# A change to a kernel

A Trainium2 kernel in raw Bass. Each change is traced through the code before it is run; then its result is given, and at the end why.

## The inputs

From the reference program:

~~~python
D_MODEL = 1024
BATCH = 1
SEQ = 256
DEPTH = 2
DEC_BATCH = 1
DEC_SEQ = 64
PAST_LEN = 256
CHUNK = 64
QBLOCK = 128
D_FF = 2816
FFN_RES_WEIGHT = 0.5
MLA_HEADS = 8
Q_LORA = 384
KV_LORA = 256
QK_NOPE = 64
QK_ROPE = 32
V_DIM = 64
MLA_WIDTH = MLA_HEADS * V_DIM
MLA_SCALE = (QK_NOPE + QK_ROPE) ** -0.5
ROPE_BASE = 10000.0
HG_HEADS = 4
HG_DK = 128
HG_DV = 128
HG_KWIDTH = HG_HEADS * HG_DK
HG_WIDTH = HG_HEADS * HG_DV
MIX_WIDTH = MLA_WIDTH + HG_WIDTH
IN_SPLITS = (Q_LORA, Q_LORA + KV_LORA, Q_LORA + KV_LORA + QK_ROPE,
             Q_LORA + KV_LORA + QK_ROPE + HG_KWIDTH,
             Q_LORA + KV_LORA + QK_ROPE + 2 * HG_KWIDTH,
             Q_LORA + KV_LORA + QK_ROPE + 2 * HG_KWIDTH + HG_WIDTH)
IN_COLS = Q_LORA + KV_LORA + QK_ROPE + 2 * HG_KWIDTH + 2 * HG_WIDTH
NORM_EPS = 1e-6
NEG_INF = -1e30
kernel_name = 'hymba_mla_hgrn2_macaron_stream'
_drawn_inputs = setup_inputs
def setup_inputs(seed: int = 0) -> dict:
    key = jax.random.key(seed)
    ks = jax.random.split(key, 19)
    def nrm(k, shape, scale):
        return jax.random.normal(k, shape, jnp.float32) * scale
    def gain(k, shape):
        return 1.0 + 0.05 * jax.random.normal(k, shape, jnp.float32)
    return {
        'x_prompt': nrm(ks[0], (BATCH, SEQ, D_MODEL), 1.0),
        'x_sample': nrm(ks[1], (DEC_BATCH, DEC_SEQ, D_MODEL), 1.0),
        'cache_mla_latent': nrm(ks[2], (DEPTH, DEC_BATCH, PAST_LEN, KV_LORA), 1.0),
        'cache_mla_krope': nrm(ks[3], (DEPTH, DEC_BATCH, PAST_LEN, QK_ROPE), 1.0),
        'state_hgrn': nrm(ks[4], (DEPTH, DEC_BATCH, HG_HEADS, HG_DK, HG_DV), 0.3),
        'norm_gains': gain(ks[5], (DEPTH, 6, D_MODEL)),
        'ffa_w_gu': nrm(ks[6], (DEPTH, D_MODEL, 2 * D_FF), D_MODEL ** -0.5),
        'ffa_w_down': nrm(ks[7], (DEPTH, D_FF, D_MODEL), D_FF ** -0.5),
        'ffb_w_gu': nrm(ks[8], (DEPTH, D_MODEL, 2 * D_FF), D_MODEL ** -0.5),
        'ffb_w_down': nrm(ks[9], (DEPTH, D_FF, D_MODEL), D_FF ** -0.5),
        'w_in': nrm(ks[10], (DEPTH, D_MODEL, IN_COLS), D_MODEL ** -0.5),
        'q_norm_gain': gain(ks[11], (DEPTH, Q_LORA)),
        'w_uq': nrm(ks[12], (DEPTH, Q_LORA, MLA_HEADS * (QK_NOPE + QK_ROPE)), Q_LORA ** -0.5),
        'kv_norm_gain': gain(ks[13], (DEPTH, KV_LORA)),
        'w_ukv': nrm(ks[14], (DEPTH, KV_LORA, MLA_HEADS * (QK_NOPE + V_DIM)), KV_LORA ** -0.5),
        'mla_out_gain': gain(ks[15], (DEPTH, MLA_WIDTH)),
        'hg_lb_logits': nrm(ks[16], (DEPTH, HG_KWIDTH), 0.5),
        'hg_norm_gain': gain(ks[17], (DEPTH, HG_DV)),
        'w_out': nrm(ks[18], (DEPTH, MIX_WIDTH, D_MODEL), MIX_WIDTH ** -0.5),
    }
def setup_inputs(seed=0):
    import zlib
    import numpy as np
    out = dict(_drawn_inputs(seed))
    spreads = {}
    factors = {}
    for name, (base, spread) in spreads.items():
        noise = np.random.default_rng([zlib.crc32(name.encode()), seed]).standard_normal(out[name].shape)
        drawn = base * np.exp(spread * noise) if base else spread * noise
        out[name] = jnp.asarray(drawn.astype(out[name].dtype))
    for name, factor in factors.items():
        out[name] = (out[name] * factor).astype(out[name].dtype)
    return out
~~~

## The kernel

This version passes the check below. Parts that the changes do not touch are left out, as marked.

~~~python
import concourse.bass as bass
from concourse import mybir
from contextlib import ExitStack
P = 128
D = 1024
DK = D // P
# ... lines 7 to 12 stand in the diff
FT = FF // P
HALF = FT // 2
H = 8
NOPE, ROPE, VD = 64, 32, 64
QK = NOPE + ROPE
SCALE = QK ** -0.5
HG = 4
EPS = 1e-6
CQ, CKV = 3, 2
GU_A, DOWN_A, MIX, GU_B, DOWN_B = 0, FT, FT + 2 * DK, 58, 58 + FT
SLOTS = 2 * (FT + 2 * DK) + 20
SLOT = 2048
DOWN_W = HALF * P
S_IN, S_UQ, S_KN, S_V, S_IN2, S_OUT = 0, 6, 8, 9, 10, 16
MIX_SLOTS = 20
MIX_WIDTH = [SLOT] * 6 + [1536] * 2 + [1024] * 2 + [SLOT] * 5 + [1024] + [SLOT] * 4
M_CQ, M_CKV, M_KR, M_KRS, M_HF, M_HQ, M_HI, M_HG, M_END = 0, 3, 5, 6, 7, 11, 15, 19, 23
M_FIRST = 12
G_NORM, G_Q, G_KV, G_MLA, G_HG, G_LB, G_OML, G_END = 0, 48, 51, 53, 57, 58, 62, 66
# ... lines 32 to 36 left out
VBLK = [(0, 128), (128, 128), (256, 64), (320, 128), (448, 128)]
KBLK = {0: [(0, 0)], 1: [(0, 0), (1, 128)], 2: [(2, 0), (3, 64), (4, 192)]}
HBLK = [(0, 128), (128, 128), (256, 64)]
# ... lines 40 to 45 stand in the diff
    pre = [("m", m) for m in range(M_FIRST)] + [("uq", j) for j in range(8)] + [("kn", j) for j in range(8)] \
        + [("v", b) for b in range(5)]
    for n, job in enumerate(pre):
# ... lines 49 to 60 left out
JOBS = _jobs()
NJ = len(JOBS)
JOB = {job: q for q, (job, _, _) in enumerate(JOBS)}
BANK = {job: bank for job, bank, _ in JOBS}
# ... lines 65 to 69 left out
FFN_SLOTS = SLOTS - MIX_SLOTS
def _ffn_slot(n):
    return n if n < MIX else n - MIX_SLOTS
# ... lines 73 to 82 left out
def trunk(nc, x_in, gains_in, cos_in, sin_in, ident_in, mask_in, wgu_in, wdn_in, wmix_in, latc_in, krc_in, s0_in,
# ... lines 84 to 95 left out
    def new(name, shape, dt=f32):
        t = at(name, shape, dt, top[0])
        top[0] += start[name][1]
        return t
# ... lines 100 to 106 left out
    h_hi, h_lo = new("h_hi", [P, DK, T], f32r), new("h_lo", [P, DK, T], f32r)
    raw = [new(f"raw{i}", [P, SLOT]) for i in range(2)]
    w_hi = [new(f"w_hi{i}", [P, SLOT], f32r) for i in range(2)]
    w_lo = [new(f"w_lo{i}", [P, SLOT], f32r) for i in range(2)]
    cos, sin = new("cos", [P, T]), new("sin", [P, T])
    ident, ones = new("ident", [P, P]), new("ones", [P, P])
    mask = new("mask", [P, NLEV, 64], u8)
    row_ind, neg = new("row_ind", [1, P]), new("neg", [1, 64])
    g_all, g = new("g_all", [P, L + 1, G_END]), new("g", [P, G_END])
    g_next = new("g_next", [P, DK])
    logit, e_logit = new("logit", [P, L, HG]), new("e_logit", [P, L, HG])
# ... lines 118 to 124 stand in the diff
    krr = new("krr", [P, T])
    mx, nmx, rs, rinv = (new(n, [P, 3, H]) for n in ("mx", "nmx", "rs", "rinv"))
    ss, sv, rn = (new(n, [P, 3]) for n in ("ss", "sv", "rn"))
    minus_half, eps = new("minus_half", [P, 3]), new("eps", [P, 1])
# ... lines 129 to 155 left out
    (mask_raw,), _ = over(start["y"][0], ("mask_raw", [P, NLEV, 64], f32))
# ... lines 157 to 159 left out
    with ctx:
        bank = [ctx.enter_context(nc.psum_tensor(f"bank{i}", [P, 512], f32)) for i in range(8)]
        sem = {}
        def S(name):
            if name not in sem:
                sem[name] = ctx.enter_context(nc.semaphore(name))
# ... lines 166 to 173 stand in the diff
                     "pt_ready pv_done rinv_ready o_evac o_ss_ready o_var_ready o_rn_ready o_att_ready "
                     "tri_zero level_done level_evac hq_up hk_up tot_up hg_silu o_sq_ready o_std_ready "
                     "o_r_ready o_t_ready o_g_ready mix_hi_ready mix_ready latc_ready krc_ready s0_ready side_out "
                     "state_out y_out lb_exp eps_ready mask_ready unread").split():
            S(name)
        block = ctx.enter_context(nc.Block())
        def nth(l, per_layer, n):
            return l * per_layer + n
# ... lines 182 to 187 left out
        def done(eng, l, job):
            eng.wait_ge(S("job_done"), nth(l, NJ, JOB[job] + 1))
        @block.sync
        def _(sp):
# ... lines 192 to 198 stand in the diff
                sp.wait_ge(S("split_done"), nth(l, SLOTS, n + 1))
                sp.dma_start(dst, src).then_inc(S(f"raw_ready{par}"), 16)
            def load_ffn(l, f, c0):
                with sp.Fori(0, FT // 2) as i:
# ... lines 203 to 209 left out
            with sp.Fori(0, L) as l:
                load_ffn(l, 0, GU_A)
                for s in range(MIX_SLOTS):
# ... lines 213 to 217 left out
                    if s == S_IN2 + 1:
                        done(sp, l, ("uq", 7))
                        sp.dma_start(s0[:, :, :], s0_in[l, :, :, :]).then_inc(S("s0_ready"), 16)
                        sp.wait_ge(S("lat_ready"), nth(l, CKV, CKV))
                        sp.dma_start(lat_out[l, :, :, :], lat[:, :, 0:T]).then_inc(S("side_out"), 16)
                        sp.wait_ge(S("krr_ready"), nth(l, 1, 1))
                        sp.dma_start(kr_out[l, :, :], krr[0:ROPE, :]).then_inc(S("side_out"), 16)
                    if s == MIX_SLOTS - 1:
                        emptied(sp, l, ("st", 2))
                        sp.dma_start(st_out[l, 0, :, :, :], s2[:, :, :]).then_inc(S("state_out"), 16)
                        sp.dma_start(st_out[l, 1, :, :, :], s_smp[:, :, :]).then_inc(S("state_out"), 16)
# ... lines 229 to 235 stand in the diff
            sp.wait_ge(S("y_out"), 16 * DK)
            sp.wait_ge(S("side_out"), 32 * L)
            sp.wait_ge(S("state_out"), 32 * L)
        @block.tensor
        def _(pe):
            def split3(out, w, blk, m_w, rhs_hi, rhs_lo, first, last):
                hi, lo = w_hi[w][:, blk:blk + m_w], w_lo[w][:, blk:blk + m_w]
                nc.tensor.matmul(out, hi, rhs_hi, start=first, stop=False)
                nc.tensor.matmul(out, hi, rhs_lo, start=False, stop=False)
# ... lines 245 to 273 stand in the diff
                    slot(l, c + s)
                    if s == 0:
                        pe.wait_ge(S("y_evac"), free)
                    for kk in range(HALF):
                        k = s * HALF + kk
                        if chunkwise:
                            pe.wait_ge(S("a_lo_ready"), nth(l, 2 * FT, f * FT + k + 3))
                        last = split3(out, s, kk * P, P, a_hi[:, k, :], a_lo[:, k, :], k == 0, k == FT - 1)
# ... lines 282 to 289 stand in the diff
                with pe.Fori(0, 3) as i:
                    for e in range(2):
                        down_chunk(l, f, i * 4 + (c0 + 2 + 2 * e), 1 - e, l * (3 * DK) + (i * 2 + (b * DK + 2 + e)),
                                   False)
                down_chunk(l, f, c0 + 14, 1, nth(l, 3 * DK, b * DK + 8), False)
                y_sum(l, b)
            def begin(l, job):
# ... lines 297 to 311 stand in the diff
                if n >= 2:
                    pe.wait_ge(S("exp_ready"), nth(l, NG, n - 1))
                for i, h in enumerate(heads):
                    out = bank[2 + n % 2][0:nq, i * nk:(i + 1) * nk]
                    last = nc.tensor.matmul(out, q_h[:, h, q0:q0 + nq], k_h[:, h, k0:k0 + nk], start=True,
                                            stop=qt == 2)
                    if qt < 2:
                        last = nc.tensor.matmul(out[:, nk - 64:nk], row_ind[:, :], neg[:, :], start=False, stop=True)
                last.then_inc(S("score_done"), 1)
            def prob_transposes(l, n):
# ... lines 322 to 327 left out
                for i, h in enumerate(heads):
                    for b, off in KBLK[qt]:
                        kb = VBLK[b][1]
                        last = nc.tensor.transpose(bank[4][0:kb, c:c + nq],
# ... lines 332 to 350 left out
            def level(l, v):
# ... lines 352 to 361 left out
                for b, (t0, nt) in enumerate(HBLK):
                    if half == 64 and b == 2:
                        continue
                    for h in range(HG):
# ... lines 366 to 374 left out
                        last = nc.tensor.matmul(out, hk[:, h, t0:t0 + nt], q, start=True, stop=True)
                last.then_inc(S("level_done"), 1)
            def head_transposes(l, job, src):
                t0, nt = HBLK[job[1]]
                e, n = _emptied(_before(job))
                wait_apart(pe, f"job_evac_{e}", nth(l, N_EVAC[e], n))
                out = bank[BANK[job]]
                for h in range(HG):
# ... lines 383 to 394 stand in the diff
                                .then_inc(S("c_sum_done"), 1)
                        if m == M_HF:
                            pe.wait_ge(S("c_acc_ready"), nth(l, 5, 5))
                            nc.tensor.matmul(bank[5][:, 0:T], ones[:, :], c_acc[:, 1, :], start=True, stop=True)\
                                .then_inc(S("c_sum_done"), 1)
                for j in range(8):
# ... lines 401 to 406 left out
                    for k in range(CQ):
                        last = split3(out, w, ((j % 4) * CQ + k) * P, P, cq_hi[:, k, :], cq_lo[:, k, :], k == 0,
# ... lines 409 to 477 left out
                for c in range(4):
                    out = begin(l, ("at", c))
                    for q0, nq, _, _ in QT:
                        qt = q0 // P
                        last = nc.tensor.transpose(out[:, q0:q0 + nq], o_att[0:nq, qt, c * P:(c + 1) * P],
# ... lines 483 to 489 left out
                for j in range(DK):
# ... lines 491 to 493 left out
                    pe.wait_ge(S("y_evac"), nth(l, 3 * DK, DK + j + 1))
                    for k in range(DK):
# ... lines 496 to 500 left out
                        last = split3(bank[4 + j % 2][:, 0:T], n % 2, ((j % 2) * DK + k) * P, P, mix_hi[:, k, :],
                                      mix_lo[:, k, :], k == 0, k == DK - 1)
# ... lines 503 to 509 stand in the diff
                mixer(l)
                gate_up_phase(l, 1, GU_B)
# ... lines 512 to 521 stand in the diff
                elif mixer_slot < S_OUT:
                    done(act, l, _last_job(mixer_slot))
                else:
                    act.wait_ge(S("out_done"), nth(l, DK, 2 * (mixer_slot - S_OUT) + 2))
            def w_high(l, n, par, w, mixer_slot=None, after_mixer=0):
                act.wait_ge(S(f"raw_ready{par}"), nth(l, 8 * SLOTS, (n - par) * 8 + 16))
                slot_free(l, n - after_mixer if mixer_slot is None else n, mixer_slot)
                nc.scalar.activation(w_hi[par][:, 0:w], raw[par][:, 0:w], ACT.Copy).then_inc(S("hi_ready"), 1)
            def silu(t, e):
                act.wait_ge(S("gs_ready"), t + 1)
                act.wait_ge(S("a_ready"), t + 1)
# ... lines 533 to 564 stand in the diff
                with act.Fori(1, HALF) as i:
                    for e in range(2):
                        w_high(l, i * 2 + (c0 + e + 1), 1 - e, SLOT, None, am)
                        silu(l * (2 * FT) + (i * 2 + (tb + e - 1)), 1 - e)
            def down_phase(l, f, c0, after):
                b, am = 2 * f, MIX_SLOTS * f
                w_high(l, c0 + 1, 1, DOWN_W, None, am)
                silu(nth(l, 2 * FT, f * FT + FT - 1), 1)
                w_high(l, c0 + 2, 0, DOWN_W, None, am)
                with act.Fori(0, 3) as i:
# ... lines 575 to 584 stand in the diff
                n = s + 1
                w_high(l, MIX + n, n % 2, MIX_WIDTH[n] if n < MIX_SLOTS else SLOT, n - 2 if n >= 2 else None)
            def c_square(l, j):
                act.wait_ge(S("job_evac_dve"), nth(l, N_EVAC["dve"], _emptied(("m", j))[1]))
                if j >= 2:
                    act.wait_ge(S("c_acc_ready"), nth(l, 5, j - 1))
                nc.scalar.activation(c_sq[:, j % 2, :], c32[:, j, :], ACT.Square).then_inc(S("c_sq_ready"), 1)
            def c_root(l, i):
                act.wait_ge(S("c_sum_done"), nth(l, 2, i + 1))
                nc.scalar.activation(c_std[:, i, :], bank[6 - i][:, 0:T], ACT.Sqrt, bias=eps[:, 0:1],
                                     scale=1.0 / (P * (CKV if i else CQ))).then_inc(S("c_std_ready"), 1)
# ... lines 596 to 602 left out
            def exps(l, n):
# ... lines 604 to 608 left out
                for i, h in enumerate(heads):
                    last = nc.scalar.activation(prob[0:nq, n % 2, i * nk:(i + 1) * nk],
                                                bank[2 + n % 2][0:nq, i * nk:(i + 1) * nk], ACT.Exp,
                                                bias=nmx[0:nq, qt, h:h + 1], scale=SCALE,
                                                accum_out=rs[0:nq, qt, h:h + 1])
                last.then_inc(S("exp_ready"), 1)
# ... lines 615 to 619 left out
            def evac(l, job, dst, src):
                done(act, l, job)
                nc.scalar.activation(dst, src, ACT.Copy).then_inc(S("job_evac_act"), 1)
# ... lines 623 to 629 stand in the diff
                    if n in (1, 2):
                        c_square(l, 2 * n - 2)
                        c_square(l, 2 * n - 1)
                    if n == 3:
                        c_square(l, 4)
                        c_root(l, 0)
                        for k in range(CQ):
                            nc.scalar.activation(cq_hi[:, k, :], c32[:, k, :], ACT.Copy,
                                                 scale=g[:, G_Q + k:G_Q + k + 1]).then_inc(S("cq_hi_ready"), 1)
# ... lines 639 to 681 left out
                for c in range(4):
                    done(act, l, ("at", c))
                    nc.scalar.activation(mix_hi[:, c, :], bank[BANK["at", c]][:, 0:T], ACT.Copy,
                                         scale=g[:, G_MLA + c:G_MLA + c + 1]).then_inc(S("mix_hi_ready"), 1)
                for h in range(HG):
                    job = ("hs", h)
                    done(act, l, job)
                    nc.scalar.activation(o_std[:, h, :], bank[BANK[job]][:, 0:T], ACT.Sqrt, bias=eps[:, 0:1],
                                         scale=1.0 / P).then_inc(S("job_evac_act"), 1)
                for h in range(HG):
                    act.wait_ge(S("o_g_ready"), nth(l, HG, h + 1))
                    nc.scalar.activation(mix_hi[:, 4 + h, :], o_hg[:, h, :], ACT.Copy).then_inc(S("mix_hi_ready"), 1)
                for j in range(DK):
# ... lines 695 to 711 stand in the diff
                mixer(l)
                gate_up_phase(l, 1, GU_B)
                down_phase(l, 1, DOWN_B, SLOT)
                boundary(l, 2, g_next)
        @block.vector
        def _(dve):
            def w_low(l, n, par, w):
                dve.wait_ge(S("hi_ready"), nth(l, SLOTS, n + 1))
                nc.vector.tensor_tensor(w_lo[par][:, 0:w], raw[par][:, 0:w], w_hi[par][:, 0:w].bitcast(f32),
                                        ALU.subtract).then_inc(S("split_done"), 1)
            def hidden_evac(t, e, used):
# ... lines 723 to 727 left out
                nc.vector.tensor_tensor(scr[:, 2 + e, :], bank[2 * e + 1][:, 0:T], rstd[:, :], ALU.mult)\
                    .then_inc(S("gu_evac"), 1)
            def hidden_split(t, e, dst_hi, dst_lo):
                dve.wait_ge(S("a_ready"), t + 3)
                nc.vector.tensor_scalar(dst_hi, scr[:, 6 + e, :], 1.0, None, ALU.mult).then_inc(S("a_hi_ready"), 1)
# ... lines 733 to 765 stand in the diff
                hidden_split(nth(l, 2 * FT, tb), 0, a_hi[:, 0, :], a_lo[:, 0, :])
                with dve.Fori(1, HALF) as i:
# ... lines 768 to 784 left out
            def mix_low(l, s):
                n = s + 1
                w_low(l, MIX + n, n % 2, MIX_WIDTH[n] if n < MIX_SLOTS else SLOT)
# ... lines 788 to 808 left out
                nc.vector.tensor_tensor(dst, src, factor, ALU.mult).then_inc(S("job_evac_dve"), 1)
# ... lines 810 to 880 left out
            def queries_up(l, v):
# ... lines 882 to 887 left out
                half = LEVELS[v - 1]
# ... lines 889 to 900 left out
                else:
# ... lines 902 to 904 left out
                    nc.vector.tensor_tensor(q, q, first.unsqueeze(3).broadcast_to([P, HG, 2, half]), ALU.mult)\
                        .then_inc(S("hq_up"), 1)
# ... lines 907 to 916 stand in the diff
                mix_low(l, 2)
                m_evac(l, 4)
# ... lines 919 to 922 left out
                nc.vector.reciprocal(r_q[:, :], c_std[:, 0, :]).then_inc(S("cr_ready"), 1)
# ... lines 924 to 1026 left out
                    nc.vector.tensor_copy(o_hg[:, h, :], bank[BANK[job]][:, 0:T]).then_inc(S("job_evac_dve"), 1)
# ... lines 1028 to 1033 left out
                for h in range(HG):
                    dve.wait_ge(S("job_evac_act"), nth(l, N_EVAC["act"], _emptied(("hs", h))[1]))
                    nc.vector.reciprocal(o_std[:, h, :], o_std[:, h, :]).then_inc(S("o_r_ready"), 1)
                    dve.wait_ge(S("o_r_ready"), nth(l, HG, h + 1))
                    nc.vector.scalar_tensor_tensor(o_hg[:, h, :], o_hg[:, h, :], g[:, G_HG:G_HG + 1], o_std[:, h, :],
                                                   ALU.mult, ALU.mult).then_inc(S("o_t_ready"), 1)
                for h in range(HG):
                    dve.wait_ge(S("mix_hi_ready"), nth(l, DK, 4 + h + 1))
                    nc.vector.tensor_tensor(mix_lo[:, 4 + h, :], o_hg[:, h, :], mix_hi[:, 4 + h, :].bitcast(f32),
# ... lines 1043 to 1049 stand in the diff
            dve.tensor_tensor(lmax[:, :], logit[:, 0, :], logit[:, 1, :], ALU.max).then_inc(S("lb_step"), 1)
            dve.wait_ge(S("lb_step"), 1)
# ... lines 1052 to 1057 stand in the diff
            dve.wait_ge(S("lb_step"), 3)
            dve.reciprocal(lsum[:, :], lsum[:, :]).then_inc(S("lb_step"), 1)
            dve.wait_ge(S("lb_step"), 4)
            dve.tensor_tensor(e_logit[:, :, :], e_logit[:, :, :], lsum[:, :].unsqueeze(1).broadcast_to([P, L, HG]),
                              ALU.mult).then_inc(S("lb_step"), 1)
            dve.wait_ge(S("lb_step"), 5)
            dve.tensor_tensor(cum[:, :, :], e_logit[:, :, :], e_logit[:, 0, :].unsqueeze(1).broadcast_to([P, L, HG]),
                              ALU.add).then_inc(S("lb_step"), 1)
            dve.wait_ge(S("lb_step"), 6)
            dve.tensor_tensor(g_all[:, 1, G_LB:G_OML], cum[:, 1, :], e_logit[:, 0, :], ALU.subtract)
            dve.tensor_tensor(g_all[:, 0, G_LB:G_OML], e_logit[:, 0, :], e_logit[:, 0, :], ALU.subtract)\
                .then_inc(S("lb_step"), 1)
            dve.wait_ge(S("lb_step"), 7)
            dve.tensor_scalar(g_all[:, 0:L, G_OML:G_END], g_all[:, 0:L, G_LB:G_OML], -1.0, 1.0, ALU.mult, ALU.add)
            for n in (1, 5):
# ... lines 1073 to 1090 stand in the diff
                pool.wait_ge(S("x_sq_ready"), before + (k + 1))
                if k == 1:
                    nc.gpsimd.tensor_tensor(x_acc[:, :], scr[:, 2, :], scr[:, 3, :], ALU.add)\
                        .then_inc(S("x_acc_ready"), 2)
# ... lines 1095 to 1123 stand in the diff
                        t = l * (2 * FT) + (i * 2 + (f * FT + e))
                        pool.wait_ge(S("gu_evac"), t + 3)
# ... lines 1126 to 1129 left out
            def keys_up(l, v):
                half = LEVELS[v - 1]
# ... lines 1132 to 1140 left out
                else:
                    k = hk[:, :, 0:TP].rearrange("p h (n two s) -> p h n two s", two=2, s=half)[:, :, :, 0, :]
                    second = tot[half][:, :, 0:4].rearrange("p h (n two) -> p h n two", two=2)[:, :, :, 1]
                    second = second.unsqueeze(3).broadcast_to([P, HG, 2, half])
# ... lines 1145 to 1150 stand in the diff
                nc.gpsimd.tensor_tensor(c_acc[:, 0, :], c_sq[:, 0, :], c_sq[:, 1, :], ALU.add)\
                    .then_inc(S("c_acc_ready"), 2)
# ... lines 1153 to 1179 left out
                    .then_inc(S("o_rn_ready"), 1)
            nc.gpsimd.memset(minus_half[:, :], -0.5)
# ... lines 1182 to 1189 stand in the diff
                gate_up_phase(l, 0)
                nc.gpsimd.tensor_copy(g_next[:, :], g_all[:, bass.ds(l + 1, 1), 0:DK]).then_inc(S("gains_ready"), 1)
# ... lines 1192 to 1199 left out
def kernel(**inputs):
# ... lines 1201 to 1207 left out
    x_in = x.T.reshape(DK, P, T).transpose(1, 0, 2)
# ... lines 1209 to 1212 left out
    half = ROPE // 2
# ... lines 1214 to 1237 left out
    rest = w_in[:, :, c + CKV * P + ROPE:]
    n = HG * P
    hq, hf, rest = rest[..., :n], rest[..., n:2 * n], rest[..., 2 * n:]
# ... lines 1241 to 1282 left out
~~~

## The check

Each version is built for the chip and then run in the instruction-level simulator with its race detector on. The run must end, and the outputs must be finite and agree with the reference within bounds. A version can fail by a data race, a semaphore race, a deadlock, NaN or inf, wrong values, a read of memory that it has not written, or a refusal by the build. The simulator fills memory that was never written with NaN and refuses most reads of bytes that still belong to an earlier tile.

## Change 1, to the kernel above

~~~diff
--- before.py
+++ after.py
@@ -7,6 +7,8 @@
 TP, TS = 256, 64
 T = TP + TS
 PAST = 256
+TB = 3
+TOK = [0, 128, T - P]
 KEYS = T + PAST
 L = 2
 FF = 2816
@@ -40,6 +42,7 @@
 LEVELS = [0, -1, 1, 2, 4, 8, 16, 32, 64]
 NLEV = len(LEVELS)
 FIRST_LEVEL_STEP = 3
+SPREAD_AT = 5
 FREE_AT_START = ("split_done", "slot_used", "gu_evac", "sg_ready", "a_ready", "a_lo_ready", "y_evac", "y_acc_ready")
 def _jobs():
     jobs = []
@@ -118,7 +121,8 @@
     lmax, lsum, cum = new("lmax", [P, HG]), new("lsum", [P, HG]), new("cum", [P, L, HG])
     y = new("y", [P, DK, T])
     scr = new("scr", [P, 8, T])
-    rstd, yr, std = new("rstd", [P, T]), new("yr", [P, T]), new("std", [P, T])
+    rstd, diag = new("rstd", [P, T]), new("diag", [P, T])
+    root, inv_root, unread_root = new("root", [P, TB]), new("inv_root", [P, TB]), new("unread_root", [P, 4])
     y_acc, x_acc = new("y_acc", [P, T]), new("x_acc", [P, T])
     lat = new("lat", [P, CKV, KEYS])
     c_sq, c_acc = new("c_sq", [P, 2, T]), new("c_acc", [P, 2, T])
@@ -166,8 +170,8 @@
             return sem[name]
         for name in ("x_loaded const_loaded raw_ready0 raw_ready1 hi_ready split_done slot_used gs_ready "
                      "gu_evac sg_ready a_ready a_hi_ready a_lo_ready out_done y_evac y_acc_ready y_sum_done "
-                     "y_std_ready yr_ready t_ready x_ready h_hi_ready h_ready x_sq_ready x_acc_ready x_sum_done "
-                     "x_std_ready rstd_ready gains_ready gains_raw lb_step ones_ready job_done job_evac_dve "
+                     "y_std_ready y_sq_last inv_ready diag_ready bc_done t_ready x_ready h_hi_ready h_ready x_sq_ready x_acc_ready x_sum_done "
+                     "x_std_ready rstd_ready ident_loaded gains_ready gains_raw lb_step ones_ready job_done job_evac_dve "
                      "job_evac_act cs_krr krr_ready c_sq_ready c_acc_ready c_sum_done c_std_ready cr_ready "
                      "lat_ready cq_hi_ready cq_ready lat_hi_ready lat_lo_ready cs_q qt_ready sig_ready "
                      "gate_ready q_rope_ready k_rope_ready score_done max_ready nmax_ready exp_ready ptr_done "
@@ -192,7 +196,6 @@
             sp.dma_start(x[:, 0:4, :], x_in[:, 0:4, :]).then_inc(S("x_loaded"), 16)
             sp.dma_start(g_all[:, 0:L, 0:G_LB], gains_in[:, :, 0:G_LB]).then_inc(S("gains_raw"), 16)
             sp.dma_start(logit[:, :, :], gains_in[:, :, G_LB:G_LB + HG]).then_inc(S("gains_raw"), 16)
-            sp.dma_start(x[:, 4:8, :], x_in[:, 4:8, :]).then_inc(S("x_loaded"), 16)
             for name in FREE_AT_START:
                 sp.sem_inc(S(name), 2)
             def load(l, n, par, dst, src):
@@ -229,7 +232,8 @@
                     w = MIX_WIDTH[s]
                     load(l, MIX + s, s % 2, raw[s % 2][:, 0:w], wmix_in[l * MIX_SLOTS + s, :, 0:w])
                 load_ffn(l, 1, GU_B)
-            load(0, L * SLOTS, 0, raw[0][:, 0:64], wgu_in[0, :, 0:64])
+            for e in range(2):
+                load(0, L * SLOTS + e, e, raw[e][:, 0:64], wgu_in[0, :, 0:64])
             for k in range(DK):
                 sp.wait_ge(S("x_ready"), L * 3 * DK - DK + k + 1)
                 sp.dma_start(x_out[:, k, :], x[:, k, :]).then_inc(S("y_out"), 16)
@@ -245,29 +249,54 @@
                 return nc.tensor.matmul(out, lo, rhs_hi, start=False, stop=last)
             def slot(l, n):
                 pe.wait_ge(S("split_done"), nth(l, SLOTS, n + 3))
-            def gu_tile(l, n, e, free, chunkwise):
+            def gu_chunk(e, k):
+                for gate_up in range(2):
+                    last = split3(bank[2 * e + gate_up][:, 0:T], e, (2 * k + gate_up) * P, P, h_hi[:, k, :],
+                                  h_lo[:, k, :], k == 0, k == DK - 1)
+                return last
+            def gu_tile(l, n, e, free):
                 slot(l, n)
                 pe.wait_ge(S("gu_evac"), free)
                 for k in range(DK):
-                    if chunkwise is not None:
-                        pe.wait_ge(S("h_ready"), chunkwise + k + 1)
-                    for gate_up in range(2):
-                        last = split3(bank[2 * e + gate_up][:, 0:T], e, (2 * k + gate_up) * P, P, h_hi[:, k, :],
-                                      h_lo[:, k, :], k == 0, k == DK - 1)
+                    last = gu_chunk(e, k)
                 last.then_inc(S("slot_used"), 1)
+            def square_sums(acc, rest):
+                for i, t0 in enumerate(TOK):
+                    nc.tensor.matmul(bank[7][:, i:i + 1], acc[:, t0:t0 + P], ones[:, 0:1], start=True, stop=False)
+                    last = nc.tensor.matmul(bank[7][:, i:i + 1], rest[:, t0:t0 + P], ones[:, 0:1], start=False,
+                                            stop=True)
+                return last
             def x_sum(l, group):
                 pe.wait_ge(S("x_acc_ready"), nth(l, 3 * DK, DK * (group + 1)))
-                nc.tensor.matmul(bank[7][:, 0:T], ones[:, :], x_acc[:, :], start=True, stop=True)\
-                    .then_inc(S("x_sum_done"), 1)
+                pe.wait_ge(S("x_sq_ready"), nth(l, 3 * DK, DK * (group + 1)))
+                square_sums(x_acc, scr[:, 2 + (DK - 1) % 6, :]).then_inc(S("x_sum_done"), 1)
+            def spread(l, n):
+                pe.wait_ge(S("diag_ready"), nth(l, 6, n + 1))
+                nc.tensor.matmul(bank[7][:, 0:T], ones[:, :], diag[:, :], start=True, stop=True)\
+                    .then_inc(S("bc_done"), 1)
             def gate_up_phase(l, f, c0):
                 tb = f * FT
                 group = 2 * f
-                gu_tile(l, c0, 0, nth(l, 2 * FT, tb + 1), nth(l, 3 * DK, DK * group))
-                x_sum(l, group)
-                gu_tile(l, c0 + 1, 1, nth(l, 2 * FT, tb + 2), None)
+                slot(l, c0)
+                for half in range(2):
+                    for e in range(2):
+                        if half == 0:
+                            pe.wait_ge(S("gu_evac"), nth(l, 2 * FT, tb + 1 + e))
+                            if e == 1:
+                                slot(l, c0 + 1)
+                        for k in range(half * DK // 2, (half + 1) * DK // 2):
+                            if e == 0:
+                                pe.wait_ge(S("h_ready"), nth(l, 3 * DK, DK * group + k + 1))
+                            last = gu_chunk(e, k)
+                            if (e, k) == (1, SPREAD_AT):
+                                spread(l, (0, None, 4)[group])
+                        if half == 1:
+                            last.then_inc(S("slot_used"), 1)
+                            if e == 0:
+                                x_sum(l, group)
                 with pe.Fori(1, FT // 2) as i:
                     for e in range(2):
-                        gu_tile(l, i * 2 + (c0 + e), e, l * (2 * FT) + (i * 2 + (tb + e + 1)), None)
+                        gu_tile(l, i * 2 + (c0 + e), e, l * (2 * FT) + (i * 2 + (tb + e + 1)))
             def down_chunk(l, f, c, e, free, chunkwise):
                 out = bank[4 + e][:, 0:T]
                 for s in range(2):
@@ -282,8 +311,9 @@
                     last.then_inc(S("slot_used"), 1)
             def y_sum(l, b):
                 pe.wait_ge(S("y_acc_ready"), nth(l, 3 * DK, DK * (b + 1) + 2))
-                nc.tensor.matmul(bank[7][:, 0:T], ones[:, :], y_acc[:, :], start=True, stop=True)\
-                    .then_inc(S("y_sum_done"), 1)
+                pe.wait_ge(S("y_sq_last"), nth(l, 3, b + 1))
+                square_sums(y_acc, scr[:, 1, :]).then_inc(S("y_sum_done"), 1)
+                spread(l, 2 * b + 1)
             def down_phase(l, f, c0):
                 b = 2 * f
                 down_chunk(l, f, c0, 0, nth(l, 3 * DK, b * DK + 1), True)
@@ -297,15 +327,20 @@
                 if _before(job) is not None:
                     emptied(pe, l, _before(job))
                 return bank[BANK[job]]
-            def m_tile(l, m, n, e):
-                out = begin(l, ("m", m))[:, 0:T]
-                if e == 0:
-                    slot(l, MIX + n)
-                for k in range(DK):
+            def m_tile(l, m, n, e, chunks=range(DK)):
+                out = bank[BANK["m", m]][:, 0:T]
+                if chunks[0] == 0:
+                    begin(l, ("m", m))
+                    if e == 0:
+                        slot(l, MIX + n)
+                for k in chunks:
                     if m == 0:
                         pe.wait_ge(S("h_ready"), nth(l, 3 * DK, DK + k + 1))
                     last = split3(out, n % 2, (e * DK + k) * P, P, h_hi[:, k, :], h_lo[:, k, :], k == 0, k == DK - 1)
-                last.then_inc(S("job_done"), 1)
+                    if (m, k) == (2, SPREAD_AT):
+                        spread(l, 2)
+                if chunks[-1] == DK - 1:
+                    last.then_inc(S("job_done"), 1)
             def scores(l, n):
                 qt, heads = GROUPS[n]
                 q0, nq, k0, nk = QT[qt]
@@ -383,12 +418,15 @@
                     last = nc.tensor.transpose(out[0:nt, h * P:(h + 1) * P], src[:, h, t0:t0 + nt], ident[:, :])
                 last.then_inc(S("job_done"), 1)
             def mixer(l):
-                for n in range(S_UQ):
+                for half in range(2):
+                    for m in range(4):
+                        m_tile(l, m, m // 2, m % 2, range(half * DK // 2, (half + 1) * DK // 2))
+                        if half == 1 and m == 0:
+                            x_sum(l, 1)
+                for n in range(2, S_UQ):
                     for e in range(2):
                         m = 2 * n + e
                         m_tile(l, m, n, e)
-                        if m == 1:
-                            x_sum(l, 1)
                         if m == M_KR:
                             pe.wait_ge(S("c_acc_ready"), nth(l, 5, 3))
                             nc.tensor.matmul(bank[6][:, 0:T], ones[:, :], c_acc[:, 0, :], start=True, stop=True)\
@@ -503,7 +541,7 @@
                     last.then_inc(S("out_done"), 1)
                 y_sum(l, 1)
             pe.wait_ge(S("ones_ready"), 2)
-            pe.wait_ge(S("const_loaded"), 16 * 4)
+            pe.wait_ge(S("ident_loaded"), 16)
             with pe.Fori(0, L) as l:
                 gate_up_phase(l, 0, GU_A)
                 down_phase(l, 0, DOWN_A)
@@ -512,10 +550,8 @@
                 down_phase(l, 1, DOWN_B)
         @block.scalar
         def _(act):
-            act.dma_start(cos[:, :], cos_in).then_inc(S("const_loaded"), 16)
-            act.dma_start(sin[:, :], sin_in).then_inc(S("const_loaded"), 16)
-            act.dma_start(ident[:, :], ident_in).then_inc(S("const_loaded"), 16)
-            act.dma_start(mask_raw[:, :, :], mask_in).then_inc(S("const_loaded"), 16)
+            act.dma_start(x[:, 4:8, :], x_in[:, 4:8, :]).then_inc(S("x_loaded"), 16)
+            act.dma_start(ident[:, :], ident_in).then_inc(S("ident_loaded"), 16)
             def slot_free(l, n, mixer_slot):
                 if mixer_slot is None:
                     act.wait_ge(S("slot_used"), nth(l, FFN_SLOTS, n + 1))
@@ -533,32 +569,43 @@
                 nc.scalar.activation(scr[:, 4 + e, :], scr[:, e, :], ACT.Silu).then_inc(S("sg_ready"), 1)
             def x_root(l, group):
                 act.wait_ge(S("x_sum_done"), nth(l, 3, group + 1))
-                nc.scalar.activation(std[:, :], bank[7][:, 0:T], ACT.Sqrt, bias=eps[:, 0:1], scale=1.0 / D)\
+                nc.scalar.activation(root[:, :], bank[7][:, 0:TB], ACT.Sqrt, bias=eps[:, 0:1], scale=1.0 / D)\
                     .then_inc(S("x_std_ready"), 1)
             def norm_chunk(before, k, gain):
                 nc.scalar.activation(h_hi[:, k, :], x[:, k, :], ACT.Copy, scale=gain).then_inc(S("h_hi_ready"), 1)
                 if k >= 6:
                     act.wait_ge(S("x_acc_ready"), before + (k - 5))
                 nc.scalar.activation(scr[:, 2 + k % 6, :], x[:, k, :], ACT.Square).then_inc(S("x_sq_ready"), 1)
-            def evac_chunk(j, e, dst, ended, count):
+            def evac_chunk(j, e, dst, gain, ended, count, last=False):
                 act.wait_ge(S("y_acc_ready"), j + 1)
                 act.wait_ge(S(ended), count)
-                nc.scalar.activation(scr[:, e, :], bank[4 + e][:, 0:T], ACT.Square)
-                nc.scalar.activation(dst, bank[4 + e][:, 0:T], ACT.Copy).then_inc(S("y_evac"), 1)
+                square = nc.scalar.activation(scr[:, e, :], bank[4 + e][:, 0:T], ACT.Square)
+                if last:
+                    square.then_inc(S("y_sq_last"), 1)
+                nc.scalar.activation(dst, bank[4 + e][:, 0:T], ACT.Copy, scale=gain).then_inc(S("y_evac"), 1)
+            def post_gain(b, j):
+                c = G_NORM + (2 * b + 1) * DK
+                return g[:, c + j:c + j + 1] if isinstance(j, int) else g[:, bass.ds(j + c, 1)]
             def boundary(l, b, gain):
+                nc.scalar.activation(unread_root[:, b:b + 1], eps[:, 0:1], ACT.Sqrt)
                 ended = ("out_done", nth(l, DK, DK)) if b == 1 else \
                     ("slot_used", nth(l, FFN_SLOTS, _ffn_slot((DOWN_A, None, DOWN_B)[b]) + 18))
-                evac_chunk(nth(l, 3 * DK, b * DK + 7), 1, y[:, 7, :], *ended)
+                evac_chunk(nth(l, 3 * DK, b * DK + 7), 1, y[:, 7, :], post_gain(b, 7), *ended, last=True)
                 act.wait_ge(S("y_sum_done"), nth(l, 3, b + 1))
-                nc.scalar.activation(std[:, :], bank[7][:, 0:T], ACT.Sqrt, bias=eps[:, 0:1], scale=1.0 / D)\
+                nc.scalar.activation(root[:, :], bank[7][:, 0:TB], ACT.Sqrt, bias=eps[:, 0:1], scale=1.0 / D)\
                     .then_inc(S("y_std_ready"), 1)
+                if b == 0:
+                    mix_high(l, 0)
+                elif b == 1:
+                    w_high(l, GU_B + 1, 1, SLOT, MIX_SLOTS - 1, MIX_SLOTS)
+                else:
+                    w_high(l, SLOTS + 1, 1, SLOT, None, MIX_SLOTS)
                 for k in range(DK):
                     act.wait_ge(S("x_ready"), nth(l, 3 * DK, b * DK + k + 1))
                     norm_chunk(nth(l, 3 * DK, DK * (b + 1)), k, gain[:, k:k + 1])
             def gate_up_phase(l, f, c0):
                 tb = f * FT
                 am = MIX_SLOTS * f
-                w_high(l, c0 + 1, 1, SLOT, MIX_SLOTS - 1 if f else None, am)
                 x_root(l, 2 * f)
                 w_high(l, c0 + 2, 0, SLOT, None, am)
                 silu(nth(l, 2 * FT, tb), 0)
@@ -575,10 +622,10 @@
                     for e in range(2):
                         w_high(l, i * 4 + (c0 + 3 + 2 * e), 1, DOWN_W, None, am)
                         evac_chunk(l * (3 * DK) + (i * 2 + (b * DK + e)), e, y[:, bass.ds(i * 2 + e, 1), :],
-                                   "slot_used", l * FFN_SLOTS + (i * 4 + (_ffn_slot(c0) + 2 * e + 4)))
+                                   post_gain(b, i * 2 + e), "slot_used", l * FFN_SLOTS + (i * 4 + (_ffn_slot(c0) + 2 * e + 4)))
                         w_high(l, i * 4 + (c0 + 4 + 2 * e), 0, DOWN_W, None, am)
                 w_high(l, c0 + 15, 1, DOWN_W, None, am)
-                evac_chunk(nth(l, 3 * DK, b * DK + 6), 0, y[:, 6, :], "slot_used",
+                evac_chunk(nth(l, 3 * DK, b * DK + 6), 0, y[:, 6, :], post_gain(b, 6), "slot_used",
                            nth(l, FFN_SLOTS, _ffn_slot(c0) + 16))
                 w_high(l, c0 + 16, 0, after, None, am)
             def mix_high(l, s):
@@ -623,7 +670,6 @@
             def mixer(l):
                 for n in range(S_UQ):
                     if n == 0:
-                        mix_high(l, 0)
                         x_root(l, 1)
                     else:
                         mix_high(l, n)
@@ -695,17 +741,25 @@
                     if j % 2 == 0:
                         mix_high(l, S_OUT + j // 2)
                     if j < DK - 1:
-                        evac_chunk(nth(l, 3 * DK, DK + j), j % 2, y[:, j, :], "out_done", nth(l, DK, j + 1))
+                        evac_chunk(nth(l, 3 * DK, DK + j), j % 2, y[:, j, :], post_gain(1, j), "out_done",
+                                   nth(l, DK, j + 1))
                 boundary(l, 1, g[:, G_NORM + 4 * DK:G_NORM + 5 * DK])
             act.wait_ge(S("gains_raw"), 32)
             act.wait_ge(S("eps_ready"), 1)
+            act.wait_ge(S("lb_step"), 2)
+            nc.scalar.activation(e_logit[:, :, :], e_logit[:, :, :], ACT.Exp).then_inc(S("lb_exp"), 1)
+            nc.scalar.activation(unread_root[:, 3:4], eps[:, 0:1], ACT.Sqrt)
             act.wait_ge(S("x_loaded"), 32)
             for k in range(DK):
+                if k == 3:
+                    w_high(0, 0, 0, SLOT)
                 norm_chunk(0, k, g_all[:, 0, k:k + 1])
-            act.wait_ge(S("lb_step"), 2)
-            nc.scalar.activation(e_logit[:, :, :], e_logit[:, :, :], ACT.Exp).then_inc(S("lb_exp"), 1)
-            w_high(0, 0, 0, SLOT)
+            w_high(0, 1, 1, SLOT)
+            act.dma_start(cos[:, :], cos_in).then_inc(S("const_loaded"), 16)
+            act.dma_start(sin[:, :], sin_in).then_inc(S("const_loaded"), 16)
+            act.dma_start(mask_raw[:, :, :], mask_in).then_inc(S("const_loaded"), 16)
             with act.Fori(0, L) as l:
+                act.wait_ge(S("gains_ready"), nth(l, 2, 1))
                 gate_up_phase(l, 0, GU_A)
                 down_phase(l, 0, DOWN_A, SLOT)
                 boundary(l, 0, g[:, G_NORM + 2 * DK:G_NORM + 3 * DK])
@@ -733,33 +787,51 @@
                 dve.wait_ge(S("a_hi_ready"), t + 1)
                 nc.vector.tensor_tensor(dst_lo, scr[:, 6 + e, :], dst_hi.bitcast(f32), ALU.subtract)\
                     .then_inc(S("a_lo_ready"), 1)
+            def factors(l, n):
+                nc.vector.reciprocal(inv_root[:, :], root[:, :]).then_inc(S("inv_ready"), 1)
+                dve.wait_ge(S("inv_ready"), nth(l, 6, n + 1))
+                nc.vector.tensor_tensor(diag[:, 0:2 * P].rearrange("p (b t) -> p b t", b=2),
+                                        ident[:, :].unsqueeze(1).broadcast_to([P, 2, P]),
+                                        inv_root[:, 0:2].unsqueeze(2).broadcast_to([P, 2, P]), ALU.mult)
+                nc.vector.tensor_scalar(diag[:, 2 * P:T], ident[:, 3 * P - T:P], inv_root[:, 2:3], None, ALU.mult)\
+                    .then_inc(S("diag_ready"), 1)
+                dve.wait_ge(S("bc_done"), nth(l, 6, n + 1))
             def x_factor(l, group):
                 dve.wait_ge(S("x_std_ready"), nth(l, 3, group + 1))
-                nc.vector.reciprocal(rstd[:, :], std[:, :]).then_inc(S("rstd_ready"), 1)
+                factors(l, 2 * group)
+                nc.vector.tensor_copy(rstd[:, :], bank[7][:, 0:T]).then_inc(S("rstd_ready"), 1)
                 dve.wait_ge(S("rstd_ready"), nth(l, 3, group + 1))
             def low_chunk(before, k, gain):
                 dve.wait_ge(S("h_hi_ready"), before + (k + 1))
                 nc.vector.scalar_tensor_tensor(h_lo[:, k, :], x[:, k, :], gain, h_hi[:, k, :].bitcast(f32), ALU.mult,
                                                ALU.subtract).then_inc(S("h_ready"), 1)
-            def boundary(l, b, post, pre):
+            def boundary(l, b, pre):
                 dve.wait_ge(S("y_std_ready"), nth(l, 3, b + 1))
-                nc.vector.reciprocal(yr[:, :], std[:, :]).then_inc(S("yr_ready"), 1)
-                dve.wait_ge(S("yr_ready"), nth(l, 3, b + 1))
-                if b == 0:
-                    dve.wait_ge(S("gains_ready"), nth(l, 2, 2))
-                for k in range(DK):
+                factors(l, 2 * b + 1)
+                t0, n0 = nth(l, 3 * DK, b * DK), nth(l, 3 * DK, DK * (b + 1))
+                def t(k):
                     if k >= 2:
-                        dve.wait_ge(S("x_ready"), nth(l, 3 * DK, b * DK + k - 1))
-                    nc.vector.scalar_tensor_tensor(scr[:, k % 2, :], y[:, k, :], post[:, k:k + 1], yr[:, :],
-                                                   ALU.mult, ALU.mult).then_inc(S("t_ready"), 1)
-                    if k >= 1:
-                        low_chunk(nth(l, 3 * DK, DK * (b + 1)), k - 1, pre[:, k - 1:k])
-                low_chunk(nth(l, 3 * DK, DK * (b + 1)), DK - 1, pre[:, DK - 1:DK])
+                        dve.wait_ge(S("x_ready"), t0 + (k - 1))
+                    nc.vector.tensor_tensor(scr[:, k % 2, :], y[:, k, :], bank[7][:, 0:T], ALU.mult)\
+                        .then_inc(S("t_ready"), 1)
+                def add(k):
+                    dve.wait_ge(S("t_ready"), t0 + (k + 1))
+                    nc.vector.tensor_tensor(x[:, k, :], x[:, k, :], scr[:, k % 2, :], ALU.add)\
+                        .then_inc(S("x_ready"), 1)
+                t(0)
+                add(0)
+                for k in range(1, DK):
+                    t(k)
+                    if k >= 2:
+                        low_chunk(n0, k - 2, pre[:, k - 2:k - 1])
+                    add(k)
+                for k in range(DK - 2, DK):
+                    low_chunk(n0, k, pre[:, k:k + 1])
             def gate_up_phase(l, f, c0):
                 tb = f * FT
-                w_low(l, c0 + 1, 1, SLOT)
                 x_factor(l, 2 * f)
                 hidden_evac(nth(l, 2 * FT, tb), 0, nth(l, FFN_SLOTS, _ffn_slot(c0) + 3))
+                dve.wait_ge(S("split_done"), nth(l, SLOTS, c0 + 4))
                 w_low(l, c0 + 2, 0, SLOT)
                 if f == 1:
                     dve.wait_ge(S("state_out"), nth(l, 32, 32))
@@ -907,10 +979,10 @@
                     up = tot[128][:, :, :]
                 nc.vector.tensor_tensor(up, first, second, ALU.mult).then_inc(S("tot_up"), 1)
             def mixer(l):
-                mix_low(l, 0)
                 x_factor(l, 1)
                 m_evac(l, 0)
                 m_evac(l, 1)
+                dve.wait_ge(S("split_done"), nth(l, SLOTS, MIX + 4))
                 mix_low(l, 1)
                 m_evac(l, 2)
                 m_evac(l, 3)
@@ -1043,7 +1115,7 @@
                                             ALU.subtract).then_inc(S("mix_ready"), 1)
                 for j in range(0, DK, 2):
                     mix_low(l, S_OUT + j // 2)
-                boundary(l, 1, g[:, G_NORM + 3 * DK:G_NORM + 4 * DK], g[:, G_NORM + 4 * DK:G_NORM + 5 * DK])
+                boundary(l, 1, g[:, G_NORM + 4 * DK:G_NORM + 5 * DK])
             dve.memset(ones[:, :], 1.0).then_inc(S("ones_ready"), 1)
             dve.memset(eps[:, :], EPS).then_inc(S("eps_ready"), 1)
             dve.wait_ge(S("gains_raw"), 32)
@@ -1052,6 +1124,8 @@
             dve.tensor_tensor(e_logit[:, :, :], logit[:, :, :], lmax[:, :].unsqueeze(1).broadcast_to([P, L, HG]),
                               ALU.subtract).then_inc(S("lb_step"), 1)
             for k in range(DK):
+                if k == 3:
+                    w_low(0, 0, 0, SLOT)
                 low_chunk(0, k, g_all[:, 0, k:k + 1])
             dve.wait_ge(S("lb_exp"), 1)
             dve.tensor_tensor(lsum[:, :], e_logit[:, 0, :], e_logit[:, 1, :], ALU.add).then_inc(S("lb_step"), 1)
@@ -1073,18 +1147,18 @@
                 cols = slice(G_NORM + n * DK, G_NORM + (n + 1) * DK)
                 dve.tensor_scalar(g_all[:, 0:L, cols], g_all[:, 0:L, cols], 0.5, None, ALU.mult)
             dve.memset(g_all[:, L, 0:DK], 1.0).then_inc(S("lb_step"), 1)
-            w_low(0, 0, 0, SLOT)
-            dve.wait_ge(S("const_loaded"), 16 * 4)
+            dve.wait_ge(S("ident_loaded"), 16)
+            dve.wait_ge(S("const_loaded"), 16 * 3)
             nc.vector.tensor_copy(mask[:, :, :], mask_raw[:, :, :]).then_inc(S("mask_ready"), 1)
             dve.wait_ge(S("mask_ready"), 1)
             with dve.Fori(0, L) as l:
                 gate_up_phase(l, 0, GU_A)
                 down_phase(l, 0, DOWN_A, SLOT)
-                boundary(l, 0, g[:, G_NORM + DK:G_NORM + 2 * DK], g[:, G_NORM + 2 * DK:G_NORM + 3 * DK])
+                boundary(l, 0, g[:, G_NORM + 2 * DK:G_NORM + 3 * DK])
                 mixer(l)
                 gate_up_phase(l, 1, GU_B)
                 down_phase(l, 1, DOWN_B, SLOT)
-                boundary(l, 2, g[:, G_NORM + 5 * DK:G_NORM + 6 * DK], g_next)
+                boundary(l, 2, g_next)
         @block.gpsimd
         def _(pool):
             def norm_sum(before, k):
@@ -1095,29 +1169,26 @@
                 else:
                     pool.wait_ge(S("x_acc_ready"), before + k)
                     nc.gpsimd.tensor_tensor(x_acc[:, :], x_acc[:, :], scr[:, 2 + k % 6, :], ALU.add)\
-                        .then_inc(S("x_acc_ready"), 1)
+                        .then_inc(S("x_acc_ready"), 2 if k == DK - 2 else 1)
             def boundary(l, b):
-                for k in range(6):
-                    x_add(l, b, k)
-                norm_sum(nth(l, 3 * DK, DK * (b + 1)), 1)
-                x_add(l, b, 6)
-                x_add(l, b, 7)
-                for k in range(2, DK):
+                w_low(l, (MIX + 1, GU_B + 1, SLOTS + 1)[b])
+                for k in range(1, DK - 1):
                     norm_sum(nth(l, 3 * DK, DK * (b + 1)), k)
-            def x_add(l, b, k):
-                pool.wait_ge(S("t_ready"), nth(l, 3 * DK, b * DK + k + 1))
-                nc.gpsimd.tensor_tensor(x[:, k, :], x[:, k, :], scr[:, k % 2, :], ALU.add).then_inc(S("x_ready"), 1)
+            def w_low(l, n):
+                pool.wait_ge(S("split_done"), nth(l, SLOTS, n + 2))
+                pool.wait_ge(S("hi_ready"), nth(l, SLOTS, n + 1))
+                nc.gpsimd.tensor_tensor(w_lo[1][:, :], raw[1][:, :], w_hi[1][:, :].bitcast(f32), ALU.subtract)\
+                    .then_inc(S("split_done"), 1)
             def y_sum(l, b):
                 base = b * DK
                 pool.wait_ge(S("y_evac"), nth(l, 3 * DK, base + 4))
                 nc.gpsimd.tensor_tensor(y_acc[:, :], scr[:, 0, :], scr[:, 1, :], ALU.add)\
                     .then_inc(S("y_acc_ready"), 2)
-                with pool.Fori(1, DK // 2) as i:
-                    for e in range(2):
-                        pool.wait_ge(S("y_evac"), l * (3 * DK) + (i * 2 + (base + e + 3)))
-                        pool.wait_ge(S("y_acc_ready"), l * (3 * DK) + (i * 2 + (base + e + 2)))
-                        nc.gpsimd.tensor_tensor(y_acc[:, :], y_acc[:, :], scr[:, e, :], ALU.add)\
-                            .then_inc(S("y_acc_ready"), 1)
+                for j in range(2, DK - 1):
+                    pool.wait_ge(S("y_evac"), nth(l, 3 * DK, base + j + 3))
+                    pool.wait_ge(S("y_acc_ready"), nth(l, 3 * DK, base + j + 2))
+                    nc.gpsimd.tensor_tensor(y_acc[:, :], y_acc[:, :], scr[:, j % 2, :], ALU.add)\
+                        .then_inc(S("y_acc_ready"), 2 if j == DK - 2 else 1)
             def gate_up_phase(l, f):
                 with pool.Fori(0, HALF) as i:
                     for e in range(2):
@@ -1145,6 +1216,7 @@
                 nc.gpsimd.tensor_tensor(k, k, second, ALU.mult).then_inc(S("hk_up"), 1)
             def mixer(l):
                 pool.wait_ge(S("rstd_ready"), nth(l, 3, 2))
+                pool.wait_ge(S("const_loaded"), 16 * 3)
                 nc.gpsimd.tensor_tensor(scr[:, 0, :], cos[:, :], rstd[:, :], ALU.mult)
                 nc.gpsimd.tensor_tensor(scr[:, 1, :], sin[:, :], rstd[:, :], ALU.mult).then_inc(S("cs_krr"), 1)
                 pool.wait_ge(S("c_sq_ready"), nth(l, 5, 2))
@@ -1182,8 +1254,9 @@
             nc.gpsimd.memset(row_ind[:, 64:P], 0.0)
             nc.gpsimd.memset(row_ind[:, 0:64], 1.0)
             nc.gpsimd.memset(neg[:, :], -1e30).then_inc(S("ones_ready"), 1)
-            for k in range(1, DK):
+            for k in range(1, DK - 1):
                 norm_sum(0, k)
+            w_low(0, 1)
             pool.wait_ge(S("lb_step"), 8)
             with pool.Fori(0, L) as l:
                 nc.gpsimd.tensor_copy(g[:, :], g_all[:, bass.ds(l, 1), :]).then_inc(S("gains_ready"), 1)
~~~

### Trace

1. Inventory, in diff order.
- `TB`, `TOK=[0,128,192]`, `SPREAD_AT=5`.
- Buffers: `yr` and `std` go; `diag`, `root`, `inv_root` and `unread_root` come.
- Semaphores: `y_sq_last`, `inv_ready`, `diag_ready`, `bc_done`, `ident_loaded` added; `yr_ready` dropped.
- SP: half of the `x` load moves to ACT; two dummy loads at the end.
- PE: first gate/up tiles and first four `m` tiles run in halves; sums become columns of bank 7; `spread` writes bank 7.
- ACT: the odd weight slot moves into `boundary`; post gain is folded into `y`; prologue reordered.
- DVE: `factors`, a new `boundary`, three `w_low` calls gone.
- Pool: takes those `w_low` calls and loses `x_add`; accumulators stop at chunk 6.

2. Space. `std` took 1280 bytes per partition; `diag` replaces `yr` at equal size; `root`, `inv_root` and `unread_root` need about 40 bytes. The total falls, and semaphores grow by four.

3. Is the token mapping right? `square_sums` has stationary `acc[:, t0:t0+P]` and moving `ones[:, 0:1]`, so column i, partition p holds token TOK[i]+p. `diag[:, 0:256]` is `ident` scaled by columns 0 and 1. `diag[:, 256:320]` takes `ident[:, 64:128]` times column 2: token 256+j is partition 64+j of the block at 192. `ones.T @ diag` then gives each token's factor on every partition. Correct.

4. Do three `start=True` groups in bank 7 damage one another? The Trainium skill (PSUM) says a first matmul clears written bits of the bank, not data. Each column's two matmuls finish before the next start, so earlier sums survive.

5. Chunk 7 is summed by PE directly. For x: `scr[:, 2 + (DK - 1) % 6, :]` is `scr[:,3]`, where `norm_chunk` k=7 puts its square. Pool k=1..6 adds 2,1,1,1,1,2 = 8 to `x_acc_ready`, the count `x_sum` waits for, together with `x_sq_ready` 8. The k=7 write over chunk 1 waits for count 2, which the first sum gives. For y: pool adds 2 for chunks 0 and 1, then 1,1,1,1,2 = 8; with the initial 2, PE's wait of 10 at b=0 is met. Chunk 7's square waits `y_acc_ready` 8, reached after j=5 (2+2+4), the last reader of `scr[:,1]`. `y_sq_last` counts one per boundary, on the Square itself. Closed.

6. Bank 7 order. The chain is PE sums, ACT `root`, DVE reciprocal and `diag`, PE `spread`, DVE read, linked by `x_sum_done` or `y_sum_done`, the std semaphore, `diag_ready`, `bc_done`. Indices are 0,1,2,3,4,5 per layer: `factors(l, 2 * group)` and `factors(l, 2*b+1)` match `(0, None, 4)[group]`, `spread(l, 2)` and `spread(l, 2 * b + 1)`. Can the next `x_sum` overwrite factors while `t(7)` reads them? It needs `x_sq_ready` 8, hence ACT chunk 7, hence `x_ready` 8, hence `add(7)`, which waits on `t_ready` of `t(7)`. For the `rstd` copy in the gate/up phases, the next `y_sum` follows the hidden evacuations that come after `rstd_ready`; in the mixer, PE's next write of bank 7 follows `m` evacuations that come after `rstd_ready`. No collision.

7. Does PE block itself? Gate/up runs e=0 k 0..3, e=1 k 0..3, e=0 k 4..7, `x_sum`, then e=1 k 4,5, `spread`. The sum precedes the spread, and `x_root` on ACT has nothing ahead of it that needs e=1 finished. In the mixer, m=0 ends, `x_sum`, m=1, then m=2 at k=5 spreads. `job_done` still rises in order m=0..3. Four output banks are open together; the bank table lines are left out, so their distinctness is not visible. The four gate/up banks are plainly 0..3.

8. Weight slots across two engines. Initially `split_done`=2, and slot n makes n+3. DVE slot 0 gives 3; pool `w_low(0, 1)` waits 3 and `hi_ready` 2, gives 4; DVE then waits `c0 + 4` = 4 before slot 2. At b=0, MIX=38: pool slot 39 waits 41, DVE waits MIX+4 = 42 before slot 40. At b=1, `mix_low(19)` makes slot 58, pool makes 59 after 61, DVE waits 62. At b=2 slot 97 waits 99, and the next layer waits 96+4=100. Every increment is ordered with the other engine's.

9. ACT's matching waits. Slot 39: `slot_used` 40 is slot 37 consumed. Slot 59: `out_done` 8. Slot 97: index 77, wait 78, FFN slot 75 consumed. Pool's full 2048 columns match `MIX_WIDTH[1]` = SLOT. The last layer's slot 193 wants `raw_ready1` = 768+784 = 1552 = 97 × 16, supplied by the second dummy load, whose own wait is 194, slot 191 split. No hang.

10. DVE `boundary`. `t(k)` rewrites `scr[:,k%2]` after `x_ready` t0+k-1, which is `add(k-2)`. `low_chunk(k-2)` precedes `add(k)`; through k=7 that needs only `h_hi` up to 5, which has no accumulator wait. Chunks 6 and 7 need pool's first sum, and pool waits first for `w_high`, which ACT issues before its norm chunks. No cycle. `t(k)` has one PSUM input, which the Trainium skill (PSUM) permits.

11. Does dropping the DVE `gains_ready` wait expose `g` or `g_next`? ACT waits `gains_ready` 2l+1 at each layer start, and DVE reads follow `h_hi_ready`. `g_next` is copied by pool before its `y_sum`, whose `y_acc_ready` ACT awaits. Pool rewrites `g` in the next layer after `w_low` saw `hi_ready` of slot 97, issued after ACT's final `post_gain` read. Post columns 1, 3, 5 agree with `(1, 5)` being halved.

12. Prologue. ACT waits `lb_step` 2, made by DVE before its chunk loop. At k=3 ACT issues slot 0 before chunk 3, and DVE waits for it there. `x_loaded` is 16 from SP plus 16 from ACT. `const_loaded` is now three DMAs; DVE and pool wait 48, and PE and DVE wait `ident_loaded` 16. `mask_raw` shares `y`; DVE copies it before the loop whose products lead to the first `y` write.

13. Legality: pool's `w_low` uses SBUF only; the dynamic `bass.ds` scale is a [P,1] column read in a form used elsewhere for `g_all`. No page settles its use as a scale.

14. Forecast: no fault found. The riskiest access is DVE's repeated read of bank 7 through `t(7)` before the next `square_sums`; PE's `pe.wait_ge(S("x_sq_ready"), ...)` closes it. Residual doubt lies in the unseen bank table and overlays. It should pass.

Verdict before the run: it passes the check (chance of passing: 80 in 100).

### Result

The version passed the check.

## Why change 1 passed

A near version failed with a semaphore race:

~~~text
SemaphoreRace: Pool (I-6155) increments semaphore 105:split_done from 3 to 4 and is not ordered after SP (I-6560)'s wait for it >= 3, which can be met by DVE (I-4842) (incremented it to 3) and also by this update: on hardware the wait may pass after either.
~~~

From that version to this one:

~~~diff
--- before.py
+++ after.py
@@ -1176,4 +1176,5 @@
                     norm_sum(nth(l, 3 * DK, DK * (b + 1)), k)
             def w_low(l, n):
+                pool.wait_ge(S("split_done"), nth(l, SLOTS, n + 2))
                 pool.wait_ge(S("hi_ready"), nth(l, SLOTS, n + 1))
                 nc.gpsimd.tensor_tensor(w_lo[1][:, :], raw[1][:, :], w_hi[1][:, :].bitcast(f32), ALU.subtract)\
~~~

The place that the near version breaks is `split_done`, which two engines now raise slot by slot: DVE after each of its slots, and Pool after slot 1 in the prologue and after slots 39, 59 and 97 counted from the start of each layer.

The semaphore starts at 2, so slot n must be the increment to n + 3. SP's `sp.wait_ge(S("split_done"), nth(l, SLOTS, n + 1))` asks for 3 before loading slot 2, meaning that slot 0 has been split and `raw[0]` is free.

In the near version Pool's `w_low(0, 1)` waited only for `hi_ready`, which ACT raises. Nothing ordered it after DVE's `w_low(0, 0, 0, SLOT)`. The message shows this: Pool takes the count from 3 to 4, yet SP's wait for 3 could be met by either engine. SP could then refill `raw[0]` while DVE still reads it; that consequence is not run.

`pool.wait_ge(S("split_done"), nth(l, SLOTS, n + 2))` makes Pool wait for 3 first, so only DVE can supply 3. In the other direction, DVE waits for `c0 + 4` or `MIX + 4` before its next slot. In the kernel before the change every printed split was DVE's.

The rule comes from the message: a counting wait must not be satisfiable by an increment that is ordered neither after it nor after the increments that it counts.

On a chip. No chip run of this version is shown, and a pass in the simulator leaves that open.

The trace in hindsight. Step 8 decided it: it recounts slot 0 to 3, Pool's wait for 3, slot 1 to 4 and DVE's wait for 4, then repeats this at slots 39, 59 and 97. Step 14 named the bank 7 read as riskiest, while the near run points at `split_done`; step 8 had already closed that.

Step 7 left the banks of the four open `m` tiles to an unprinted table, and step 13 left the dynamic `bass.ds` scale undecided. The pass settles both for the build and simulator only.

To carry over. When a change moves some increments of a counting semaphore to a second engine and some wait counts only part of the increments, check that each engine's increment is ordered after the other's previous increment or after every wait that counts it, since a third engine's wait may otherwise be met by the wrong one.
